# A change to a kernel

A Trainium2 kernel in raw Bass. Each change is traced through the code before it is run; then its result is given, and at the end why.

## The inputs

From the reference program:

~~~python
D_MODEL = 1024
BATCH = 1
SEQ = 2048
DEPTH = 1
GRID_W = 64
CTX_LEN = 256
D_MIX = D_MODEL
D_CONF = D_MIX // 4
D_SC = D_MIX // 4
GLA_HEADS = 4
GLA_DK = D_MIX // 4 // GLA_HEADS
GLA_DV = D_MIX // 2 // GLA_HEADS
GLA_RANK = 16
GLA_TAU = 16.0
GLA_CHUNK = 32
CONF_K = 31
SC_K = 3
N_EXPERTS = 16
EC_FACTOR = 2
D_EXPERT = D_MODEL
EPS = 1e-6
CONF_IN = 2 * D_CONF
GLA_QK = GLA_HEADS * GLA_DK
GLA_V = GLA_HEADS * GLA_DV
SC_IN = 3 * D_SC
OFF_Q = CONF_IN
OFF_K = OFF_Q + GLA_QK
OFF_V = OFF_K + GLA_QK
OFF_AF = OFF_V + GLA_V
OFF_AB = OFF_AF + GLA_RANK
OFF_R = OFF_AB + GLA_RANK
OFF_SC = OFF_R + GLA_V
D_IN = OFF_SC + SC_IN
SPLITS = [OFF_Q, OFF_K, OFF_V, OFF_AF, OFF_AB, OFF_R, OFF_SC]
kernel_name = 'hybrid_conformer_gla_shortconv_ec_moe_dit'
_drawn_inputs = setup_inputs
def setup_inputs(seed: int = 0) -> dict:
    key = jax.random.key(seed)
    ks = jax.random.split(key, 32)
    f32 = jnp.float32
    nrm = lambda k, shape, scale: jax.random.normal(k, shape, f32) * scale
    L = DEPTH
    return {
        'x': nrm(ks[0], (BATCH, SEQ, D_MODEL), 1.0),
        'c': nrm(ks[1], (BATCH, D_MODEL), 1.0),
        'ctx': nrm(ks[2], (BATCH, CTX_LEN, D_MODEL), 1.0),
        'c_ctx': nrm(ks[3], (D_MODEL,), 1.0),
        'ada_w': nrm(ks[4], (L, D_MODEL, 6 * D_MODEL), 0.5 * D_MODEL ** -0.5),
        'ada_b': nrm(ks[5], (L, 6 * D_MODEL), 0.02),
        'norm1_w': 1.0 + nrm(ks[6], (L, D_MODEL), 0.02),
        'norm2_w': 1.0 + nrm(ks[7], (L, D_MODEL), 0.02),
        'w_in': nrm(ks[8], (L, D_MODEL, D_IN), D_MODEL ** -0.5),
        'conf_dw_w': nrm(ks[9], (L, CONF_K, D_CONF), CONF_K ** -0.5),
        'conf_dw_b': nrm(ks[10], (L, D_CONF), 0.02),
        'conf_ln_w': 1.0 + nrm(ks[11], (L, D_CONF), 0.02),
        'conf_ln_b': nrm(ks[12], (L, D_CONF), 0.02),
        'gla_wa_f': nrm(ks[13], (L, GLA_RANK, GLA_QK), GLA_RANK ** -0.5),
        'gla_ba_f': nrm(ks[14], (L, GLA_QK), 0.02),
        'gla_wa_b': nrm(ks[15], (L, GLA_RANK, GLA_QK), GLA_RANK ** -0.5),
        'gla_ba_b': nrm(ks[16], (L, GLA_QK), 0.02),
        'gla_gn_w': 1.0 + nrm(ks[17], (L, GLA_V), 0.02),
        'sc_w': nrm(ks[18], (L, SC_K, D_SC), SC_K ** -0.5),
        'sc_b': nrm(ks[19], (L, D_SC), 0.02),
        'w_out': nrm(ks[20], (L, D_MIX, D_MODEL), D_MIX ** -0.5),
        'router_w': nrm(ks[21], (L, D_MODEL, N_EXPERTS), D_MODEL ** -0.5),
        'exp_w1': nrm(ks[22], (L, N_EXPERTS, D_MODEL, D_EXPERT), D_MODEL ** -0.5),
        'exp_w3': nrm(ks[23], (L, N_EXPERTS, D_MODEL, D_EXPERT), D_MODEL ** -0.5),
        'exp_w2': nrm(ks[24], (L, N_EXPERTS, D_EXPERT, D_MODEL), D_EXPERT ** -0.5),
        'final_norm_w': 1.0 + nrm(ks[25], (D_MODEL,), 0.02),
    }
def setup_inputs(seed=0):
    import zlib
    import numpy as np
    out = dict(_drawn_inputs(seed))
    spreads = {}
    factors = {'ctx': 6.679,
     'c_ctx': 8.0,
     'norm1_w': 6.098,
     'norm2_w': 23.129,
     'conf_dw_b': 64.0,
     'conf_ln_w': 200.0,
     'conf_ln_b': 200.0,
     'gla_wa_f': 3.759,
     'gla_ba_f': 64.0,
     'gla_wa_b': 2.969,
     'gla_ba_b': 64.0,
     'gla_gn_w': 64.0,
     'sc_b': 64.0,
     'final_norm_w': 22.204}
    for name, (base, spread) in spreads.items():
        noise = np.random.default_rng([zlib.crc32(name.encode()), seed]).standard_normal(out[name].shape)
        drawn = base * np.exp(spread * noise) if base else spread * noise
        out[name] = __import__('jax').numpy.asarray(drawn.astype(out[name].dtype))
    for name, factor in factors.items():
        out[name] = (out[name] * factor).astype(out[name].dtype)
    return out
~~~

## The kernel

This version passes the check below. Parts that the changes do not touch are left out, as marked.

~~~python
import math
from contextlib import ExitStack
import concourse.bass as bass
from concourse import mybir
F32 = mybir.dt.float32
F32R = mybir.dt.float32r
BF16 = mybir.dt.bfloat16
F16 = mybir.dt.float16
I32 = mybir.dt.int32
U32 = mybir.dt.uint32
ALU = mybir.AluOpType
ACT = mybir.ActivationFunctionType
AX = mybir.AxisListType
P = 128
D = 1024
KD = D // P
L = 2048
# ... lines 18 to 25 left out
HEADS = 4
# ... lines 27 to 36 left out
NB = 512
# ... lines 38 to 47 left out
    def sb(name, shape, dt=F32):
        return stack.enter_context(nc.sbuf_tensor(name, shape, dt))
# ... lines 50 to 59 left out
def rsqrt(nc, link, y, x, t):
    link(nc.vector.tensor_scalar(y.bitcast(I32), x.bitcast(I32), 1, None, ALU.logical_shift_right))
    link(nc.vector.tensor_scalar(y.bitcast(I32), y.bitcast(I32), -1.0, float(0x5F3759DF), ALU.mult, ALU.add))
    for _ in range(3):
        link(nc.vector.tensor_tensor(t, y, y, ALU.mult))
        link(nc.vector.scalar_tensor_tensor(t, t, -0.5, x, ALU.mult, ALU.mult))
        link(nc.vector.scalar_tensor_tensor(y, t, 1.5, y, ALU.add, ALU.mult))
def phase_project(nc, v, sem, block, low, top, tail):
# ... lines 68 to 144 left out
    with ExitStack() as st:
        sb, _ = alloc(nc, st)
        zbuf, acc = sb("zbuf", [P, L]), sb("acc", [P, L])
        zone = nc.sbuf_base
        kd, qd, vt = sb("kd", [P, NB]), sb("qd", [P, NB]), sb("vt", [P, NB])
# ... lines 150 to 156 stand in the diff
        fac_k, fac_q = sb("fac_k", [P, NB // P, 2]), sb("fac_q", [P, NB // P, 2])
        one = sb("one", [P, 1])
        wraw = sb("wraw", [P, KD, P])
        gap = sb("gap", [P, 8])
# ... lines 161 to 163 left out
        v.state = [nc.alloc_sbuf_tensor_at(f"state{g}", [P, NPAIR, DV], F32, offset=top + g * NPAIR * DV * 4)
# ... lines 165 to 188 left out
        S = {n: sem("b_" + n) for n in (
            "w_loaded", "w_hi_ready", "w_lo_ready", "multiplied", "act_read", "gate_ready", "z_ready", "tap_added",
            "conv_stored", "cleared", "filled", "cut", "mask_ready", "wab_loaded0", "wab_loaded1", "a_loaded",
            "k_loaded", "q_loaded", "v_loaded",
            "logits_ready", "head_exps", "head_products", "v_turned",
            "k_turned", "v_read", "k_read", "updated", "u_read", "forward_ready", "u_stored", "q4p_stored", "scores_ready",
            "early_copied", "late_copied", "masked", "outputs_ready", "o_read", "o_stored", "rows_loaded",
# ... lines 196 to 204 left out
        v.done = {"multiplied": (S["multiplied"], NU), "act_read": (S["act_read"], act_reads(NU - 1)),
                  "z_ready": (S["z_ready"], dve_reads(NU - 1)), "o_stored": (S["o_stored"], 16 * 4 * HEADS),
                  "q4p_stored": (S["q4p_stored"], 16 * 4 * HEADS), "conv_stored": (S["conv_stored"], 32),
                  "rows_stored": (S["rows_stored"], 32), "u_read": (S["u_read"], NJ), "forward_ready": (S["forward_ready"], forward_steps(NJ - 1)),
                  "a_ready": (S["head_products"], through(PRODUCTS, NJ - 1, "a")),
      "k_read": (S["k_read"], NJ), "o_read": (S["o_read"], 4 * HEADS),
                  "logits_ready": (S["logits_ready"], NJ)}
        for r in range(1, 9):
            v.done[f"area{r}"] = (S["multiplied"], LAST + r)
# ... lines 214 to 216 left out
        def wait(eng, s, value):
            if value > 0:
                eng.wait_ge(S[s], value)
# ... lines 220 to 261 left out
        def back_step(dve, g, k):
# ... lines 263 to 265 left out
            nc.vector.scalar_tensor_tensor(v.state[g][B, c, :], v.state[g][B, c + 1, :], v.pair_decay[B, g, c:c + 1],
                                           v.state[g][B, c, :], ALU.mult, ALU.add).then_inc(backward[g], 1)
        @block.sync
        def _(sp):
# ... lines 270 to 275 left out
            def gate_weights(h):
                if h >= 2:
                    sp.wait_ge(S["logits_ready"], 5 * (h - 1))
                for f, (wa, ba) in enumerate(((v.gla_wa_f, v.gla_ba_f), (v.gla_wa_b, v.gla_ba_b))):
                    d = slice(f * DK, (f + 1) * DK)
                    sp.dma_start(wab[f * RANK:(f + 1) * RANK, h % 2, d], wa[0, :, h * DK:(h + 1) * DK]
                                 ).then_inc(S[f"wab_loaded{h % 2}"], 16)
                    sp.dma_start(wab[32:33, h % 2, d], ba[0:1, h * DK:(h + 1) * DK]
                                 ).then_inc(S[f"wab_loaded{h % 2}"], 16)
            def part_loads(j):
# ... lines 286 to 292 stand in the diff
                if p == 0:
                    wait_stored(sp, max(tile_at[OFF_K + P * (h // 2)], tile_at[V_OF[h]]))
                elif p == 1:
                    wait_stored(sp, tile_at[OFF_Q + P * (h // 2)])
                wait(sp, "logits_ready", j)
                sp.dma_start(af[0:32, 0:w], v.uT[OFF_A:OFF_A + 32, o:o + w]).then_inc(S["a_loaded"], 16)
# ... lines 299 to 312 left out
            def part_stores(j):
                h, p = parts[j]
                np_ = span(j)[1] // P
                sp.wait_ge(S["u_read"], j + 1)
                sp.wait_ge(S["forward_ready"], forward_steps(j))
# ... lines 318 to 321 left out
                if lat(j):
                    sp.wait_ge(S["o_read"], lat_before(j) + 1)
# ... lines 324 to 363 left out
            sp.wait_ge(S["cleared"], 1)
# ... lines 365 to 374 left out
            for u in range(NSLOT):
# ... lines 376 to 391 left out
                if u == conv_stop[1]:
# ... lines 393 to 396 left out
                    for g in range(HEADS):
                        sp.dma_start(v.state[g][F, 1:NSTEP + 1, :], v.upd[g, F, 1:NSTEP + 1, :]).then_inc(state_loaded[g], 16)
                        sp.dma_start(v.state[g][B, 1:NPAIR, :], v.upd[g, B, 1:NPAIR, :]).then_inc(state_loaded[g], 16)
                tail.sync_ahead(sp, u - LAST)
        @block.gpsimd
        def _(pool):
# ... lines 403 to 409 left out
            def query_store(j):
                h, p = parts[j]
                if lat(j):
                    wait_products(pool, j, "q4p")
                    pool.dma_start(v.prep[h, :, (p - 1) * NB:p * NB], q4[:, :]).then_inc(S["q4p_stored"], 16)
            pool.memset(v.ident[:, :], 0.0).then_inc(S["constants_set"], 1)
            pool.memset(v.epsc[:, :], EPS).then_inc(S["constants_set"], 1)
            pool.memset(one[:, :], 1.0).then_inc(S["constants_set"], 1)
            pool.memset(swide[:, :, :], 0.0).then_inc(S["constants_set"], 1)
            pool.wait_ge(S["constants_set"], 4)
            pool.affine_select(out=v.ident[:, :], in_=v.ident[:, :], compare_op=ALU.not_equal, fill=1.0,
# ... lines 421 to 428 stand in the diff
            pool.memset(fac_q[:, :, :], 1.0).then_inc(S["filled"], 1)
            pool.memset(m_up[:, :], 1.0).then_inc(S["filled"], 1)
            pool.wait_ge(S["filled"], 5)
# ... lines 432 to 441 left out
        def _(act):
# ... lines 443 to 467 left out
            def logs(j):
# ... lines 469 to 476 left out
                nc.scalar.activation(ke[:, 0:w], ke[:, 0:w], ACT.Ln, bias=1.0).then_inc(S["head_exps"], 1)
# ... lines 478 to 483 left out
            def exps(j):
# ... lines 485 to 504 left out
                nc.scalar.activation(q1[:, :], dm[:, :], ACT.Exp, bias=lnq[:, :], scale=1.0 / TAU).then_inc(S["head_exps"], 1)
                wait_exps(act, j, "q1_decay")
                nc.scalar.activation(dm[:, :], dm[:, :], ACT.Exp, scale=-1.0 / TAU).then_inc(S["head_exps"], 1)
                nc.scalar.activation(bs[:, :], bs[:, :], ACT.Exp, bias=lnq[:, :], scale=1.0 / TAU).then_inc(S["head_exps"], 1)
            def key_rows(j):
# ... lines 510 to 512 left out
                nc.scalar.activation(ktok[:, 0:np_, :], bvk[:, 0:np_ * P], ACT.Copy).then_inc(S["k_read"], 1)
# ... lines 514 to 519 left out
            def update(j):
# ... lines 521 to 523 left out
                nc.scalar.activation(ust[B, 0:np_, :], bu[B, 0:np_ * P], ACT.Copy).then_inc(S["u_read"], 1)
            def outputs(j):
# ... lines 526 to 528 left out
                nc.scalar.activation(ost[:, :], bsf[:, :], ACT.Copy).then_inc(S["o_read"], 1)
# ... lines 530 to 534 left out
            def root(g):
                c = slice(2 * g, 2 * g + 2)
                act.wait_ge(S["squares_ready"], 2 * g + 2)
                nc.scalar.activation(msq[:, c], ssq[:, c], ACT.Ln, bias=v.epsc[:, :], scale=1.0 / D
# ... lines 539 to 551 left out
            def modulate(n):
# ... lines 553 to 556 left out
                nc.scalar.activation(hf[n % 4][:, :], tpb[n % 4][:, 0:2 * P], ACT.Identity,
                                     bias=v.shift1[:, s, k:k + 1], scale=v.scale1[:, s, k:k + 1]
# ... lines 559 to 605 left out
        def _(dve):
# ... lines 607 to 620 left out
            def deferred(d):
# ... lines 622 to 634 left out
                nc.vector.scalar_tensor_tensor(to, xb[d % 5][:, :], col, to, ALU.mult, ALU.add).then_inc(S["piece_added"], 1)
# ... lines 636 to 638 left out
            def rows():
                dve.wait_ge(S["rows_loaded"], 48)
                dve.wait_ge(S["mods_turned"], 1)
                nc.vector.tensor_tensor(m16[:, :], bsf[0:16, 0:P], a16[:, :], ALU.add).then_inc(S["rows_ready"], 1)
                nc.vector.tensor_tensor(m8, bsf[0:8, P:2 * P], a8, ALU.add).then_inc(S["rows_link"], 1)
                dve.wait_ge(S["rows_link"], 1)
                nc.vector.scalar_tensor_tensor(m8, m8, 1.0, n8, ALU.add, ALU.mult).then_inc(S["rows_ready"], 1)
            def masks(j):
# ... lines 647 to 652 left out
                nc.vector.scalar_tensor_tensor(pt[:, :, :], v.ident[:, :].unsqueeze(1).to_broadcast(wide), 1.0, pt[:, :, :],
                                               ALU.add, ALU.mult).then_inc(S["masked"], 1)
            def decays(j):
# ... lines 656 to 663 left out
                nc.vector.tensor_tensor_scan(bs[F, 0:w], begin[F, 0:w], ke[F, 0:w], 0.0, ALU.mult, ALU.add)
                nc.vector.tensor_tensor_scan(bs[B, 0:w][:, ::-1], begin[B, 0:w], ke[B, 0:w][:, ::-1], 0.0,
                                             ALU.mult, ALU.add).then_inc(S["head_products"], 1)
# ... lines 667 to 677 left out
                nc.vector.tensor_tensor(gsum[:, 0:np_], end2[:, :, 0], end2[:, :, 1], ALU.add).then_inc(S["head_products"], 1)
# ... lines 679 to 709 left out
            def forward(j):
# ... lines 711 to 716 left out
                for t in range(nf):
                    wait(dve, "forward_ready", n + t)
                    if c0 + t == 0:
                        nc.vector.tensor_copy(ust[F, 0, :], bu[F, 0:P]).then_inc(S["forward_ready"], 1)
                    else:
                        of = t - 1 if t else (1 if c0 == 2 else 3)
                        nc.vector.scalar_tensor_tensor(ust[F, t, :], ust[F, of, :], v.pair_decay[F, h, c0 + t:c0 + t + 1],
                                                       bu[F, t * P:(t + 1) * P], ALU.mult, ALU.add
                                                       ).then_inc(S["forward_ready"], 1)
            def tap(ch, k):
# ... lines 727 to 730 left out
                if k == 0:
                    dve.wait_ge(S["z_ready"], 4 * (ch + 1))
                    wait(dve, "conv_stored", 16 * ch)
                    nc.vector.tensor_scalar(acc[:, :], zbuf[:, :], wcol, v.vcol[:, R_DWB + ch:R_DWB + ch + 1],
                                            ALU.mult, ALU.add).then_inc(S["tap_added"], 1)
# ... lines 736 to 738 left out
                nc.vector.scalar_tensor_tensor(a3[:, :, lo:hi], z3[:, :, lo + s:hi + s], wcol,
                                               a3[:, :, lo:hi], ALU.mult, ALU.add).then_inc(S["tap_added"], 1)
# ... lines 741 to 754 left out
            link(nc.vector.tensor_scalar(st2, st1, 1.0, None, ALU.add))
# ... lines 756 to 773 left out
            link(nc.vector.tensor_tensor(modt, bvk[:, 0:32].rearrange("p (j s) -> p s j", s=2),
                                         v.vcol[:, R_AB:R_AB + 16].unsqueeze(1).to_broadcast([P, 2, 16]), ALU.add))
            link(nc.vector.tensor_copy(v.shift1[:, :, :], modt[:, :, 0:8]))
            nc.vector.scalar_tensor_tensor(v.scale1[:, :, :], modt[:, :, 8:16], 1.0,
                                           v.vcol[:, R_N1:R_N1 + 8].unsqueeze(1).to_broadcast([P, 2, 8]),
                                           ALU.add, ALU.mult).then_inc(S["mod_ready"], 1)
# ... lines 780 to 785 left out
            done = [0, 0]
            for u in range(NSLOT):
# ... lines 788 to 796 left out
                for ch in range(2):
                    if conv_start[ch] <= u < conv_stop[ch]:
                        upto = -(-CONF_K * (u + 1 - conv_start[ch]) // (conv_stop[ch] - conv_start[ch]))
                        for k in range(done[ch], upto):
                            tap(ch, k)
                        done[ch] = upto
# ... lines 803 to 821 left out
            assert done == [CONF_K, CONF_K]
        @block.tensor
        def _(pe):
# ... lines 825 to 877 left out
            def logits(j):
# ... lines 879 to 884 left out
                nc.tensor.matmul(zb[:, 0:w], wab[:, h % 2, :], af[:, 0:w], start=True, stop=True
# ... lines 886 to 890 left out
            def scores(j):
# ... lines 892 to 894 left out
                wait(pe, "o_read", n)
# ... lines 896 to 909 left out
            def update(j):
                pe.wait_ge(S["k_read"], j + 1)
                pe.wait_ge(S["v_read"], j + 1)
                wait(pe, "u_read", j)
                if j:
                    pe.wait_ge(S["forward_ready"], forward_steps(j - 1))
# ... lines 916 to 937 left out
            for u in range(NSLOT):
# ... lines 939 to 946 left out
                if u - 1 in begins:
# ... lines 948 to 950 left out
                    wait(pe, "k_read", j)
# ... lines 952 to 966 left out
def tail_stage(nc, v, sem, low, high):
    NBK, TILES = L // NB, NB // P
    HALF = D // 2
    NQ = 2 * NT
    def cols(t):
        return slice((t % TILES) * P, (t % TILES + 1) * P)
# ... lines 973 to 979 left out
    if True:
# ... lines 981 to 995 left out
        qp = [take(f"qp{i}", [P, NB]) for i in range(2)]
        sq, rs = [take(f"sq{i}", [P, NB]) for i in range(2)], [take(f"rs{i}", [P, NB]) for i in range(2)]
        ones = take("ones", [P, P])
        sr = [take(f"sr{i}", [P, NB]) for i in range(2)]
# ... lines 1000 to 1007 left out
        def gates_of(i):
            return (sr_first if i < HEADS else sr)[i % 2]
        def short_of(m):
            return scu_first if m < 2 else scu
        by, (bt, bl, bm, bi, bn) = v.bank[0:3], v.bank[3:8]
        S = {n: sem("d_" + n) for n in (
            "ones_set", "conv_loaded", "query_loaded0", "query_loaded1", "gate_loaded0", "gate_loaded1", "short_loaded",
            "w_loaded0", "w_loaded1", "w_hi_ready", "w_lo_ready",
            "mean_ready", "centred", "squares_ready", "squares_summed", "log_ready", "root_ready", "scaled",
            "inter_ready", "added", "gated", "silu_ready", "short_product", "short_link", "short_ready",
            "mods_loaded", "router_loaded", "x_loaded0", "x_loaded1",
            "cat_hi_ready", "cat_lo_ready", "y_ready", "y_read", "x2_ready", "row_squares", "row_log", "row_root",
# ... lines 1020 to 1025 stand in the diff
        def stages_done(eng, r):
            for s, n in v.stage_done[r]:
                eng.wait_ge(s, n)
        def wait(eng, s, value):
            if value > 0:
                eng.wait_ge(S[s], value)
# ... lines 1032 to 1034 left out
        def block_in(sp, n):
            if n >= 2:
                sp.wait_ge(S["cat_lo_ready"], TILES * (n - 1))
            if n == 1:
                sp.wait_ge(S["gated"], HEADS)
                sp.wait_ge(S["short_ready"], 2)
            wait(sp, "centred", n)
            for ch in range(2):
                sp.dma_start(cat[n % 2][:, ch, :], v.accT[ch * P:(ch + 1) * P, n * NB:(n + 1) * NB]
                             ).then_inc(S["conv_loaded"], 16)
            for h in range(HEADS):
                wait(sp, "added", HEADS * (n - 1) + h + 1)
# ... lines 1047 to 1057 stand in the diff
        def short_in(sp, m):
            n, ch = divmod(m, 2)
            wait(sp, "short_ready", m)
            lo, hi = max(0, n * NB - 1), min(L, (n + 1) * NB + 1)
            to = lo - (n * NB - 1)
            for j in range(3):
                r = OFF_SC + j * DCONF + ch * P
                sp.dma_start(short_of(m)[:, j, to:to + hi - lo], v.uT[r:r + P, LC + lo:LC + hi]
                             ).then_inc(S["short_loaded"], 16)
        def sync_ahead(sp, r):
# ... lines 1068 to 1075 stand in the diff
            if r == 4:
# ... lines 1077 to 1103 stand in the diff
                gate_in(sp, HEADS * n + 2)
                gate_in(sp, HEADS * n + 3)
            sp.wait_ge(S["recycled"], 1)
            sp.wait_ge(S["gated"], HEADS * NBK)
# ... lines 1108 to 1112 left out
        def pool_ahead(pool, r):
            if r == 0:
                done(pool, "logits_ready")
                pool.memset(ones[:, :], 1.0).then_inc(S["ones_set"], 1)
            if r in (4, 6):
                done(pool, f"area{r}")
# ... lines 1119 to 1121 left out
        def pool_body(pool):
# ... lines 1123 to 1131 left out
            done(pool, "multiplied")
# ... lines 1133 to 1151 left out
        def pe_mean(pe, n):
            pe.wait_ge(S["conv_loaded"], 32 * (n + 1))
            wait(pe, "log_ready", 5 * (n - 1) + 1)
            for ch in range(2):
                last = nc.tensor.matmul(bm[:, :], ones[:, :], cat[n % 2][:, ch, :], start=(ch == 0), stop=(ch == 1))
            last.then_inc(S["mean_ready"], 1)
        def pe_spread(pe, n):
            pe.wait_ge(S["centred"], n + 1)
            for ch in range(2):
                pe.wait_ge(S["squares_ready"], 6 * n + ch + 1)
                nc.tensor.matmul(bm[:, :], ones[:, :], sq[ch][:, :], start=(ch == 0), stop=(ch == 1)
                                 ).then_inc(S["squares_summed"], 1)
        def pe_inter(pe, i):
            n, h = divmod(i, HEADS)
            if n == 0:
# ... lines 1167 to 1182 stand in the diff
                pe_mean(pe, n)
            if k < 4:
                pe_inter(pe, HEADS * n + k)
            if k == 1:
                pe_spread(pe, n)
            if 2 <= k < 6:
# ... lines 1189 to 1198 stand in the diff
                if half == 0:
                    pe.wait_ge(S["cat_lo_ready"], t + 1)
                wait(pe, "y_read", q - 2)
                c = slice(half * HALF, (half + 1) * HALF)
# ... lines 1203 to 1208 left out
            def turn(t, b):
# ... lines 1210 to 1213 left out
                for j in range(4):
                    k = 4 * b + j
                    last = nc.tensor.transpose((bi if apart else bt)[:, j * P:(j + 1) * P],
                                               h2[t % 2][:, k * P:(k + 1) * P], v.ident[:, :])
                last.then_inc(S["turned"], 1)
            def route(t):
                pe.wait_ge(S["turn_read"], 2 * t + 2)
                if t == 0:
                    pe.wait_ge(S["router_loaded"], 16)
                wait(pe, "exp_ready", t)
                for k in range(KD):
                    last = nc.tensor.matmul(bl[:, 0:NE], h2t[:, k, :], rw[:, k, :], start=(k == 0), stop=(k == KD - 1))
# ... lines 1226 to 1233 stand in the diff
                    multiply(q)
                if q % 2 and 0 <= (q - 5) // 2 < NT:
                    route((q - 5) // 2)
# ... lines 1237 to 1240 left out
                for n, k in mixing(q):
                    pe_mix(pe, n, k)
# ... lines 1243 to 1257 left out
        def w_high(act, k):
            act.wait_ge(S[f"w_loaded{k // 4}"], 16)
            nc.scalar.activation(wo_hi[k // 4][:, k % 4, :], raw[k // 4][:, k % 4, :], ACT.Copy).then_inc(S["w_hi_ready"], 1)
        def act_square(act, n, s):
            wait(act, "squares_summed", 6 * n + s - 1)
            if s < 2:
                act.wait_ge(S["centred"], n + 1)
            else:
                act.wait_ge(S["added"], HEADS * n + s - 1)
            nc.scalar.activation(sq[s % 2][:, :], cat[n % 2][:, s, :], ACT.Square).then_inc(S["squares_ready"], 1)
        def act_root(act, n, r):
# ... lines 1269 to 1275 stand in the diff
        def act_silu(act, n):
            act.wait_ge(S["scaled"], 5 * n + 1)
            for ch in range(2):
                z = cat[n % 2][:, ch, :]
                nc.scalar.activation(z, z, ACT.Silu, bias=v.vcol[:, R_LNB + ch:R_LNB + ch + 1],
                                     scale=v.vcol[:, R_LNW + ch:R_LNW + ch + 1]).then_inc(S["silu_ready"], 1)
            nc.scalar.preload_act_table_set("natural_log_exp_and_others")
        def act_mix(act, n, k):
            if k == 1:
                act_square(act, n, 0)
                act_square(act, n, 1)
            if 2 <= k < 6:
                act_square(act, n, k)
            if 2 <= k < 7:
                act_root(act, n, k - 2)
            if k == 6:
                act_silu(act, n)
# ... lines 1293 to 1303 stand in the diff
                if t % TILES == 0:
                    n = t // TILES
                    act.wait_ge(S["gated"], HEADS * (n + 1))
                    act.wait_ge(S["silu_ready"], 2 * (n + 1))
                    act.wait_ge(S["short_ready"], 2 * (n + 1))
                nc.scalar.activation(ct_hi[t % 2][:, :, :], cat[t // TILES % 2][:, :, cols(t)], ACT.Copy
                                     ).then_inc(S["cat_hi_ready"], 1)
            def row_root(t):
# ... lines 1312 to 1316 left out
                nc.scalar.activation(lns[:, c], ssq[:, c], ACT.Ln, bias=v.epsc[:, :], scale=1.0 / D
# ... lines 1318 to 1320 left out
            def turned(t, b):
# ... lines 1322 to 1324 left out
                nc.scalar.activation(h2t[:, 4 * b:4 * b + 4, :], (bi if apart else bt)[:, :].rearrange(
                    "p (k c) -> p k c", c=P), ACT.Copy).then_inc(S["turn_read"], 1)
            def expo(t):
# ... lines 1328 to 1339 stand in the diff
                if q % 2 == 0 and 0 <= (q - 4) // 2 < NT:
                    turned((q - 4) // 2, 0)
                if q % 2 and 0 <= (q - 5) // 2 < NT:
# ... lines 1343 to 1345 left out
                for n, k in mixing(q):
                    act_mix(act, n, k)
# ... lines 1348 to 1353 left out
        def w_low(dve, k):
            dve.wait_ge(S["w_hi_ready"], k + 1)
            nc.vector.tensor_tensor(wo_lo[k // 4][:, k % 4, :], raw[k // 4][:, k % 4, :], wo_hi[k // 4][:, k % 4, :],
                                    ALU.subtract).then_inc(S["w_lo_ready"], 1)
        def dve_centre(dve, n):
            dve.wait_ge(S["mean_ready"], n + 1)
            z = cat[n % 2][:, 0:2, :]
            nc.vector.scalar_tensor_tensor(z, bm[:, :].unsqueeze(1).to_broadcast([P, 2, NB]), -1.0 / DCONF, z,
                                           ALU.mult, ALU.add).then_inc(S["centred"], 1)
        def dve_add(dve, i):
            n, h = divmod(i, HEADS)
# ... lines 1365 to 1371 stand in the diff
            nc.vector.tensor_tensor(z, z, rs[5 * n % 2][:, :].unsqueeze(1).to_broadcast([P, 2, NB]), ALU.mult
                                    ).then_inc(S["scaled"], 1)
        def dve_gate(dve, i):
            n, h = divmod(i, HEADS)
            r = 5 * n + 1 + h
            o = cat[n % 2][:, 2 + h, :]
            dve.wait_ge(S["root_ready"], r + 1)
            nc.vector.scalar_tensor_tensor(o, o, v.vcol[:, R_GN + h:R_GN + h + 1], rs[r % 2][:, :], ALU.mult, ALU.mult
                                           ).then_inc(S["scaled"], 1)
            dve.wait_ge(S["scaled"], r + 1)
            dve.wait_ge(S[f"gate_loaded{i % 2}"], 16 * (i // 2 + 1))
            nc.vector.tensor_tensor(o, o, gates_of(i)[:, :], ALU.mult).then_inc(S["gated"], 1)
# ... lines 1384 to 1388 left out
        def dve_short(dve, m):
            n, ch = divmod(m, 2)
            lo, hi = (1 if n == 0 else 0), (NB + 1 if n == NBK - 1 else NB + 2)
            z, y = short_of(m)[:, 2, :], cat[n % 2][:, 6 + ch, :]
            def w(t):
                return v.vcol[:, R_SCW + 2 * t + ch:R_SCW + 2 * t + ch + 1]
            dve.wait_ge(S["short_loaded"], 48 * (m + 1))
            if n >= 2:
                dve.wait_ge(S["cat_lo_ready"], TILES * (n - 1))
            dve_short_link(dve, nc.vector.tensor_tensor(z[:, lo:hi], z[:, lo:hi], short_of(m)[:, 1, lo:hi], ALU.mult))
            dve_short_link(dve, nc.vector.tensor_scalar(y, z[:, 1:NB + 1], w(1), v.vcol[:, R_SCB + ch:R_SCB + ch + 1],
                                               ALU.mult, ALU.add))
            dve_short_link(dve, nc.vector.scalar_tensor_tensor(y[:, lo:], z[:, lo:NB], w(0), y[:, lo:], ALU.mult, ALU.add))
            dve_short_link(dve, nc.vector.scalar_tensor_tensor(y[:, :hi - 2], z[:, 2:hi], w(2), y[:, :hi - 2],
                                                      ALU.mult, ALU.add))
            nc.vector.tensor_tensor(y, y, short_of(m)[:, 0, 1:NB + 1], ALU.mult).then_inc(S["short_ready"], 1)
        def dve_mix(dve, n, k):
            i = HEADS * n
            if k == 1:
                dve_centre(dve, n)
            if 1 <= k < 5:
                dve_add(dve, i + k - 1)
            if k == 2:
                dve_short(dve, 2 * n)
            if k == 3:
                dve_scale_conv(dve, n)
            if 4 <= k < 7:
                dve_gate(dve, i + k - 4)
            if k == 5:
                dve_short(dve, 2 * n + 1)
# ... lines 1419 to 1429 stand in the diff
                nc.vector.tensor_tensor(ct_lo[t % 2][:, :, :], cat[t // TILES % 2][:, :, cols(t)], ct_hi[t % 2][:, :, :],
                                        ALU.subtract).then_inc(S["cat_lo_ready"], 1)
            def result(q):
# ... lines 1433 to 1445 left out
                nc.vector.tensor_tensor(xt[t % 2][:, c], xt[t % 2][:, c], y, ALU.add).then_inc(S["x2_ready"], 1)
            def normal(t):
# ... lines 1448 to 1451 left out
                nc.vector.tensor_tensor(h2[t % 2][:, :], h2[t % 2][:, :], mb[:, 1, :], ALU.add).then_inc(S["h2_ready"], 1)
            def soft_max(t):
                dve.wait_ge(S["logits_ready"], t + 1)
                nc.vector.tensor_reduce(nmax[:, t:t + 1], bl[:, 0:NE], AX.X, ALU.max, negate=True
                                        ).then_inc(S["max_ready"], 1)
            def normalise(t):
                dve.wait_ge(S["exp_ready"], t + 1)
                nc.vector.reciprocal(erec[:, t:t + 1], esum[:, t:t + 1]).then_inc(S["soft_link"], 1)
# ... lines 1460 to 1470 stand in the diff
                if q % 2 == 0 and 0 <= (q - 6) // 2 < NT:
                    soft_max((q - 6) // 2)
                if q % 2 and 0 <= (q - 7) // 2 < NT:
                    normalise((q - 7) // 2)
                for n, k in mixing(q):
                    dve_mix(dve, n, k)
# ... lines 1477 to 1494 left out
def route_stage(nc, v, sem, low, high):
# ... lines 1496 to 1509 left out
    if True:
# ... lines 1511 to 1517 left out
        onesb, before, far = (take(n, [P, P], BF16, 2) for n in ("onesb", "before", "far"))
# ... lines 1519 to 1538 left out
        S = {n: sem("r_" + n) for n in (
            "apart_ready", "row_ready", "quarter_ready", "steps_made", "mask8_ready", "scan_set", "steps_set", "lanes_ready",
            "before_ready", "far_ready", "same_ready",
            "aff_turned", "aff_stored", "silu_ready", "bias_loaded", "parts_counted", "counts_summed", "thr_spread", "thr_turned",
            "masks_ready", "scans_ready", "above_ranked", "ties_ranked", "above_read", "hot_low_ready", "low_weighted",
            "tokens_placed", "hot_high_ready", "blocks_ready", "found_ready", "list_ready", "gate_ready",
# ... lines 1545 to 1616 left out
        def emit(block):
# ... lines 1618 to 1670 left out
            def _(act):
                act.wait_ge(S["lanes_ready"], 1)
                act.wait_ge(S["row_ready"], 2)
                nc.scalar.activation(pick[:, :, :], lanes[:, :, :], ACT.Abs, bias=row16[:, 0:1]
                                     ).then_inc(S["pick_far"], 1)
                act.wait_ge(S["pick_far"], 1)
                nc.scalar.activation(pick[:, :, :], pick[:, :, :], ACT.Relu, bias=1.0, scale=-1.0
# ... lines 1678 to 1687 left out
            def _(dve):
# ... lines 1689 to 1697 left out
                for i in range(ROUNDS):
                    tried = cand[:, :] if i else steps_of[:, 0, :]
                    dve.wait_ge(S["steps_made"], i + 2)
                    for j in range(3):
                        nc.vector.tensor_scalar(over[:, j, :], afft[:, :], tried[:, j + 1:j + 2].bitcast(F32), None,
                                                ALU.is_ge, ALU.add, accum_out=part_count[:, j:j + 1]
# ... lines 1704 to 1710 left out
                    if i < EXACT:
                        link(nc.vector.tensor_scalar(cand[:, :], base[:, :], inc[:, 0:1], None, ALU.add))
                    else:
                        link(nc.vector.tensor_scalar(step[:, :], inc[:, 0:1], 0.0, None, ALU.add))
# ... lines 1715 to 1724 left out
                for i, (src, cum) in enumerate(((above, cum_above), (eq, cum_eq))):
                    dve.wait_ge(S["masks_ready"], i + 1)
                    nc.vector.tensor_tensor_scan(flat(cum[:, :, :]), flat(begin[:, :, :]), flat(src[:, :, :]), 0.0,
                                                 ALU.mult, ALU.add).then_inc(S["scans_ready"], 1)
# ... lines 1729 to 1732 left out
                link(nc.vector.tensor_scalar(high16[:, :, :], token_major, HALF_WAY - (SUB - 1) / 2, None, ALU.add))
                link(nc.vector.scalar_tensor_tensor(low16[:, :, :], token_major, HALF_WAY, high16[:, :, :],
                                                    ALU.add, ALU.subtract))
# ... lines 1736 to 1756 left out
                def gate_rows(i):
                    c = slice(i * 512, (i + 1) * 512)
                    return nc.vector.tensor_tensor(v.gate2[:, c], bgate[i][:, :], bias2[:, c], ALU.add)
                gate_rows(0)
                dve.wait_ge(S["list_ready"], 1)
                for s, bank in enumerate((btok, bcnt)):
                    nc.vector.tensor_scalar(v.gidx[s][:, :], bank[:, 0:1], 0.0, None, ALU.add
# ... lines 1764 to 1783 left out
def phase_experts(nc, v, sem, block, start):
    NI, NR = 24, 4
    FD = KD
    with ExitStack() as st:
        _, ps = alloc(nc, st)
        at = [start]
        def sb(name, shape, dt=F32):
            tile = nc.alloc_sbuf_tensor_at(name, shape, dt, offset=at[0])
            at[0] += -(-math.prod(shape[1:]) * 4 // 32) * 32
            return tile
# ... lines 1794 to 1812 left out
        bt = [ps(f"ebt{i}", [P, 512]) for i in range(2)]
        by = [ps(f"eby{i}", [P, 512]) for i in range(4)]
        S = {n: sem("e_" + n) for n in (
            "w_hi_ready", "w_lo_ready", "item_multiplied", "silu_ready", "hidden_ready", "hidden_hi_ready",
            "hidden_lo_ready", "turned", "x_hi_ready", "x_lo_ready", "y_ready", "gathered0", "gathered1",
            "scattered0", "scattered1", "scatter_over", "gates_loaded0", "gates_loaded1", "scatter_index_ready",
            "pause_set", "carried", "weight_loaded", "squares_ready", "row_ready", "rows_stored", "sum_ready",
            "row_log_ready", "row_root_ready", "last_summed", "picked_ready", "picked_stored", "dve_link")}
# ... lines 1821 to 1824 left out
        def wait(eng, s, value):
            if not isinstance(value, int) or value > 0:
                eng.wait_ge(s, value)
# ... lines 1828 to 1848 left out
        if True:
# ... lines 1850 to 1867 left out
            def _(pool):
                def carry(n):
                    wait(pool, S["carried"], n)
                    pool.tensor_tensor(pause[:, 1:2], pause[:, 0:1], pause[:, 0:1], ALU.add).then_inc(S["carried"], 1)
# ... lines 1872 to 1897 left out
                def scatter(s):
                    pool.indirect_dma_start(out=v.x2d, out_offset=bass.IndirectOffsetOnAxis(ap=sidx[s][:, :], axis=0),
                                            in_=yo[s][:, :], in_offset=None, compute_op=ALU.add
# ... lines 1901 to 1922 left out
            def _(pe):
                def turn(e, j):
# ... lines 1925 to 1928 left out
                    for k in range(4):
                        last = nc.tensor.transpose(bt[j % 2][:, k * P:(k + 1) * P],
# ... lines 1931 to 1977 left out
            def _(act):
# ... lines 1979 to 1990 left out
                def tok_hi(e, j):
                    s, k0 = j // 2, 4 * (j % 2)
                    act.wait_ge(S["turned"], e * 4 + (j + 1))
                    nc.scalar.activation(xt_hi[:, k0:k0 + 4, s * P:(s + 1) * P],
                                         bt[j % 2][:, :].rearrange("p (k c) -> p k c", c=P), ACT.Copy
# ... lines 1996 to 2003 left out
                def root(first, end):
                    c = slice(first, end)
                    act.wait_ge(S["squares_ready"], end)
                    nc.scalar.activation(msq[:, c], ssq[:, c], ACT.Ln, bias=v.epsc[:, :], scale=1.0 / D
# ... lines 2008 to 2059 left out
            def _(dve):
# ... lines 2061 to 2073 left out
                def tok_lo(e, j):
                    s, k0 = j // 2, 4 * (j % 2)
                    dve.wait_ge(S["x_hi_ready"], e * 4 + (j + 1))
                    nc.vector.tensor_tensor(xt_lo[:, k0:k0 + 4, s * P:(s + 1) * P],
                                            bt[j % 2][:, :].rearrange("p (k c) -> p k c", c=P),
                                            xt_hi[:, k0:k0 + 4, s * P:(s + 1) * P], ALU.subtract).then_inc(S["x_lo_ready"], 1)
                def index(dst, e, s, signal):
                    nc.vector.tensor_scalar(dst[s][:, :], v.tok[:, :, s][:, bass.ds(e, 1)], 0.0, None, ALU.add
                                            ).then_inc(signal, 1)
                def roots(first, end):
                    c = slice(first, end)
                    dve.wait_ge(S["squares_ready"], end)
                    link(nc.vector.tensor_scalar(msq[:, c], ssq[:, c], 1.0 / D, EPS, ALU.mult, ALU.add))
# ... lines 2087 to 2095 left out
                def picked(s):
# ... lines 2097 to 2106 left out
                    nc.vector.tensor_tensor(yo[s][:, :], yo[s][:, :], xs[s][:, :], ALU.add).then_inc(S["sum_ready"], 1)
# ... lines 2108 to 2175 left out
def trunk_kernel(nc, v):
    in_use = []
    v.prep, v.intra, v.upd, v.modrows = (nc.dram_tensor(n, shape, F32, kind="Internal").ap() for n, shape in (
        ("prep", (HEADS, P, L)), ("intra", (HEADS, P, L)), ("upd", (HEADS, P, L // P + 2, DV)), ("modrows", (3 * D,))))
# ... lines 2180 to 2183 left out
    with ExitStack() as keep:
        sb, ps = alloc(nc, keep)
        v.ident = sb("ident", [P, P])
        v.epsc = sb("epsc", [P, 1])
# ... lines 2188 to 2248 left out
~~~

## The check

Each version is built for the chip and then run in the instruction-level simulator with its race detector on. The run must end, and the outputs must be finite and agree with the reference within bounds. A version can fail by a data race, a semaphore race, a deadlock, NaN or inf, wrong values, a read of memory that it has not written, or a refusal by the build. The simulator fills memory that was never written with NaN and refuses most reads of bytes that still belong to an earlier tile. The race detector takes semaphore waits and drains, with what follows from them, as order. Queue order serves between TensorE's matmuls and transposes, except in the row-tile case below; on another engine it does not order a compute instruction's write after an earlier compute instruction's read, whatever the distance. It also counts as data races, when nothing orders them, two engines on one PSUM bank and 32-partition quadrant, reads included; two matmuls from different row tiles of one tiling mode into one bank and quadrant; and two Pool instructions in which different Q7 cores both read or both write the same 16 partitions, the cores being counted from each operand's start partition. A wait on an engine's compute instruction covers its earlier compute instructions. Most reads of SBUF or PSUM bytes last written under another tensor's name are refused, padding included.

## Change 1, to the kernel above

~~~diff
--- before.py
+++ after.py
@@ -150,7 +150,7 @@
         ke, bs, dm, q1, kc, q4, kp = (sb(n, [P, NB]) for n in ("ke", "bs", "dm", "q1", "kc", "q4", "kp"))
         ktok, vtok, ust = (sb(n, [P, 4, P]) for n in ("ktok", "vtok", "ust"))
         pt, ost = sb("pt", [P, 4, P]), sb("ost", [P, NB])
-        wab, af = sb("wab", [33, 2, P]), sb("af", [33, NB])
+        wab, af = sb("wab", [P, 2, P]), sb("af", [P, NB])
         begin, m_up = sb("begin", [P, NB], BF16), sb("m_up", [P, P])
         lnq = sb("lnq", [P, 1])
         mg, gsum = sb("mg", [P, 2, NB // CH]), sb("gsum", [P, NB // P])
@@ -286,7 +286,7 @@
                 h, p = parts[j]
                 o, w = span(j)
                 if j == 0:
-                    sp.wait_ge(S["cleared"], 2)
+                    sp.wait_ge(S["cleared"], 3)
                     sp.wait_ge(S["pieces_summed"], 3)
                 if j == 1:
                     sp.wait_ge(S["rows_stored"], 32)
@@ -421,8 +421,10 @@
                                base=0, pattern=[[-1, P]], channel_multiplier=1).then_inc(S["constants_set"], 1)
             pool.memset(wab[:, :, :], 0.0).then_inc(S["cleared"], 1)
             pool.wait_ge(S["cleared"], 1)
+            pool.memset(af[:, :], 0.0).then_inc(S["cleared"], 1)
+            pool.wait_ge(S["cleared"], 2)
             pool.memset(af[32:33, :], 1.0).then_inc(S["cleared"], 1)
-            pool.wait_ge(S["cleared"], 2)
+            pool.wait_ge(S["cleared"], 3)
             pool.memset(begin[:, :], 1.0).then_inc(S["filled"], 1)
             pool.memset(lnq[:, :], -0.5 * math.log(DK)).then_inc(S["filled"], 1)
             pool.memset(fac_k[:, :, :], 1.0).then_inc(S["filled"], 1)
@@ -1020,6 +1022,12 @@
             "h2_link", "h2_ready", "x2_stored0", "x2_stored1", "h2_stored0", "h2_stored1", "turned", "turn_read",
             "logits_ready", "max_ready", "exp_ready", "soft_link", "aff_ready", "left", "recycled")}
         o_loaded = [sem(f"d_o{h}") for h in range(HEADS)]
+        def inter_bank(i):
+            return bt if i < HEADS and i % 2 else bi
+        def norm_bank(i):
+            return bl if i < HEADS and i % 2 else bn
+        def query_of(i):
+            return sr[i % 2] if i in (2, 3) else qp[i % 2]
         def done(eng, *names):
             for n in names:
                 eng.wait_ge(*v.done[n])
@@ -1047,11 +1055,13 @@
                 sp.dma_start(cat[n % 2][:, 2 + h, :], v.intra[h, :, n * NB:(n + 1) * NB]).then_inc(o_loaded[h], 16)
         def query_in(sp, i):
             n, h = divmod(i, HEADS)
-            wait(sp, "inter_ready", i - 1)
-            sp.dma_start(qp[i % 2][:, :], v.prep[h, :, n * NB:(n + 1) * NB]).then_inc(S[f"query_loaded{i % 2}"], 16)
+            wait(sp, "inter_ready", i - 1 if i >= 6 else (i - 3 if i >= 4 else 0))
+            sp.dma_start(query_of(i)[:, :], v.prep[h, :, n * NB:(n + 1) * NB]).then_inc(S[f"query_loaded{i % 2}"], 16)
         def gate_in(sp, i):
             n, h = divmod(i, HEADS)
             wait(sp, "gated", i - 1)
+            if i in (HEADS, HEADS + 1):
+                sp.wait_ge(S["inter_ready"], HEADS)
             r = OFF_R + h * DV
             sp.dma_start(gates_of(i)[:, :], v.uT[r:r + DV, LC + n * NB:LC + (n + 1) * NB]
                          ).then_inc(S[f"gate_loaded{i % 2}"], 16)
@@ -1068,8 +1078,8 @@
             if r == 2:
                 done(sp, "area2")
                 block_in(sp, 0)
-                query_in(sp, 0)
-                query_in(sp, 1)
+                for i in range(HEADS):
+                    query_in(sp, i)
                 stages_done(sp, 2)
                 gate_in(sp, 0)
                 gate_in(sp, 1)
@@ -1077,27 +1087,29 @@
                 stages_done(sp, 4)
                 short_in(sp, 0)
             if r == 5:
-                query_in(sp, 2)
                 short_in(sp, 1)
-            if r == 6:
-                query_in(sp, 3)
-            if r == 8:
+            if r == 7:
                 gate_in(sp, 2)
                 gate_in(sp, 3)
         def sync_body(sp):
             done(sp, "multiplied", "rows_stored")
+            block_in(sp, 1)
             sp.dma_start(mb[:, :, :], v.modrows.rearrange("(j n) -> j n", n=D).partition_broadcast(P)
                          ).then_inc(S["mods_loaded"], 16)
+            query_in(sp, HEADS)
+            query_in(sp, HEADS + 1)
             stages_done(sp, 8)
             sp.sem_inc(S["left"], 1)
             sp.dma_start(rw[:, :, :], v.router_w[0].rearrange("(k p) e -> p k e", p=P)).then_inc(S["router_loaded"], 16)
             for n in range(1, NBK):
-                query_in(sp, HEADS * n)
-                query_in(sp, HEADS * n + 1)
+                if n > 1:
+                    query_in(sp, HEADS * n)
+                    query_in(sp, HEADS * n + 1)
                 short_in(sp, 2 * n)
                 gate_in(sp, HEADS * n)
                 gate_in(sp, HEADS * n + 1)
-                block_in(sp, n)
+                if n > 1:
+                    block_in(sp, n)
                 query_in(sp, HEADS * n + 2)
                 short_in(sp, 2 * n + 1)
                 query_in(sp, HEADS * n + 3)
@@ -1167,16 +1179,16 @@
                 pe.wait_ge(*v.state_loaded[h])
                 pe.wait_ge(*v.backward[h])
             pe.wait_ge(S[f"query_loaded{i % 2}"], 16 * (i // 2 + 1))
-            wait(pe, "added", i)
+            wait(pe, "added", i if n else i - 1)
             for j in range(TILES):
-                last = nc.tensor.matmul(bi[:, j * P:(j + 1) * P], v.state[h][:, TILES * n + j + 1, :],
-                                        qp[i % 2][:, j * P:(j + 1) * P], start=True, stop=True)
+                last = nc.tensor.matmul(inter_bank(i)[:, j * P:(j + 1) * P], v.state[h][:, TILES * n + j + 1, :],
+                                        query_of(i)[:, j * P:(j + 1) * P], start=True, stop=True)
             last.then_inc(S["inter_ready"], 1)
         def pe_norm(pe, i):
             n, h = divmod(i, HEADS)
             pe.wait_ge(S["squares_ready"], 6 * n + 3 + h)
-            wait(pe, "log_ready", 5 * n + 1 + h if h else 5 * n)
-            nc.tensor.matmul(bn[:, :], ones[:, :], sq[h % 2][:, :], start=True, stop=True
+            wait(pe, "log_ready", (5 * n + 1 + h if h else 5 * n) if n else (h if h >= 2 else 0))
+            nc.tensor.matmul(norm_bank(i)[:, :], ones[:, :], sq[h % 2][:, :], start=True, stop=True
                              ).then_inc(S["squares_summed"], 1)
         def pe_mix(pe, n, k):
             if k == 0:
@@ -1189,10 +1201,18 @@
                 pe_norm(pe, HEADS * n + k - 2)
         def tensor_ahead(pe, r):
             if r == 3:
-                done(pe, "u_read", "forward_ready", "k_read", "o_read")
+                done(pe, "u_read", "forward_ready", "k_read", "o_read", "a_ready")
                 pe.wait_ge(S["ones_set"], 1)
-            if 3 <= r < 9:
-                pe_mix(pe, 0, r - 3)
+                pe_mean(pe, 0)
+                pe_inter(pe, 0)
+                pe_inter(pe, 1)
+            if r == 4:
+                pe_spread(pe, 0)
+                pe_inter(pe, 2)
+                pe_inter(pe, 3)
+            if r in (5, 6):
+                pe_norm(pe, 2 * (r - 5))
+                pe_norm(pe, 2 * (r - 5) + 1)
         def tensor_body(pe):
             def multiply(q):
                 t, half = divmod(q, 2)
@@ -1226,8 +1246,6 @@
                 last.then_inc(S["logits_ready"], 1)
             done(pe, "act_read", "z_ready", "a_ready")
             pe.sem_inc(S["left"], 1)
-            for k in range(6, 8):
-                pe_mix(pe, 0, k)
             n_gate = 0
             for q in range(NQ + 6):
                 if q < NQ:
@@ -1269,7 +1287,7 @@
             i = 5 * n + r
             act.wait_ge(S["squares_summed"], 6 * n + r + 2)
             wait(act, "scaled", i - 1)
-            nc.scalar.activation(rs[i % 2][:, :], (bn if r else bm)[:, :], ACT.Ln, bias=v.epsc[:, :],
+            nc.scalar.activation(rs[i % 2][:, :], (norm_bank(HEADS * n + r - 1) if r else bm)[:, :], ACT.Ln, bias=v.epsc[:, :],
                                  scale=1.0 / (DV if r else DCONF)).then_inc(S["log_ready"], 1)
             act.wait_ge(S["log_ready"], i + 1)
             nc.scalar.activation(rs[i % 2][:, :], rs[i % 2][:, :], ACT.Exp, scale=-0.5).then_inc(S["root_ready"], 1)
@@ -1293,11 +1311,27 @@
         def scalar_ahead(act, r):
             if r == 3:
                 nc.scalar.preload_act_table_set("natural_log_exp_and_others")
-            if 3 <= r < 9:
-                act_mix(act, 0, r - 3)
-            if 6 <= r < 9:
-                w_high(act, 2 * (r - 6))
-                w_high(act, 2 * (r - 6) + 1)
+            if r == 4:
+                act_square(act, 0, 0)
+                act_square(act, 0, 1)
+                w_high(act, 0)
+                w_high(act, 1)
+            if r == 5:
+                act_square(act, 0, 2)
+                act_square(act, 0, 3)
+                act_root(act, 0, 0)
+                w_high(act, 2)
+                act_silu(act, 0)
+            if r == 6:
+                act_square(act, 0, 4)
+                act_square(act, 0, 5)
+                act_root(act, 0, 1)
+                act_root(act, 0, 2)
+                w_high(act, 3)
+            if r == 7:
+                act_root(act, 0, 3)
+                act_root(act, 0, 4)
+                w_high(act, 4)
         def scalar_body(act):
             def cat_hi(t):
                 wait(act, "y_ready", 2 * (t - 1))
@@ -1328,12 +1362,11 @@
                 act.wait_ge(S["max_ready"], t + 1)
                 nc.scalar.activation(v.aff[:, t, :], bl[:, 0:NE], ACT.Exp, bias=nmax[:, t:t + 1],
                                      accum_out=esum[:, t:t + 1]).then_inc(S["exp_ready"], 1)
-            for k in range(6, 8):
-                act_mix(act, 0, k)
-                w_high(act, k)
             done(act, "multiplied")
             act.sem_inc(S["left"], 1)
             cat_hi(0)
+            for k in range(5, 8):
+                w_high(act, k)
             for q in range(NQ + 7):
                 if q % 2 == 0 and 0 <= (q - 2) // 2 < NT:
                     row_root((q - 2) // 2)
@@ -1365,7 +1398,7 @@
             dve.wait_ge(S["inter_ready"], i + 1)
             dve.wait_ge(o_loaded[h], 16 * (n + 1))
             o = cat[n % 2][:, 2 + h, :]
-            nc.vector.tensor_tensor(o, o, bi[:, :], ALU.add).then_inc(S["added"], 1)
+            nc.vector.tensor_tensor(o, o, inter_bank(i)[:, :], ALU.add).then_inc(S["added"], 1)
         def dve_scale_conv(dve, n):
             dve.wait_ge(S["root_ready"], 5 * n + 1)
             z = cat[n % 2][:, 0:2, :]
@@ -1419,11 +1452,27 @@
             if k == 6:
                 dve_gate(dve, i + 3)
         def vector_ahead(dve, r):
-            if 3 <= r < 9:
-                dve_mix(dve, 0, r - 3)
-            if 6 <= r < 9:
-                w_low(dve, 2 * (r - 6))
-                w_low(dve, 2 * (r - 6) + 1)
+            if r == 4:
+                dve_centre(dve, 0)
+                dve_add(dve, 0)
+                dve_add(dve, 1)
+            if r == 5:
+                w_low(dve, 0)
+                w_low(dve, 1)
+                dve_add(dve, 2)
+                dve_add(dve, 3)
+                dve_scale_conv(dve, 0)
+                dve_short(dve, 0)
+                w_low(dve, 2)
+            if r == 6:
+                dve_gate(dve, 0)
+                dve_gate(dve, 1)
+                dve_short(dve, 1)
+                w_low(dve, 3)
+            if r == 7:
+                dve_gate(dve, 2)
+                dve_gate(dve, 3)
+                w_low(dve, 4)
         def vector_body(dve):
             def cat_lo(t):
                 dve.wait_ge(S["cat_hi_ready"], t + 1)
@@ -1460,11 +1509,10 @@
                 dve.wait_ge(S["soft_link"], t + 1)
                 nc.vector.tensor_scalar(v.aff[:, t, :], v.aff[:, t, :], erec[:, t:t + 1], None, ALU.mult
                                         ).then_inc(S["aff_ready"], 1)
-            for k in range(6, 8):
-                dve_mix(dve, 0, k)
-                w_low(dve, k)
             dve.sem_inc(S["left"], 1)
             cat_lo(0)
+            for k in range(5, 8):
+                w_low(dve, k)
             for q in range(NQ + 8):
                 if 0 <= q - 1 < NQ:
                     result(q - 1)
~~~

### Trace

1. Hunks in order.
 - `wab`, `af`: 33 partitions become 128. Bytes per partition are unchanged.
 - `part_loads`: the wait on `cleared` goes from 2 to 3.
 - Pool: an added memset of all of `af`, then a wait at 2, the ones row, and a wait at 3.
 - Tail helpers: `inter_bank` (bt for i = 1, 3, else bi), `norm_bank` (bl for i = 1, 3, else bn), `query_of` (sr for i = 2, 3, else qp).
 - `query_in`: new wait on `inter_ready`. `gate_in`: extra wait for i = 4, 5.
 - `sync_ahead`: queries 0..3 at r=2; gates 2, 3 at r=7. `sync_body`: block 1 and queries 4, 5 hoisted.
 - `pe_inter`, `pe_norm`: relaxed waits for n = 0, banks by helper.
 - `tensor_ahead`, `scalar_ahead`, `vector_ahead`: block 0 packed into r = 3..7. `w_high`, `w_low` rearranged.
 - Bodies: block 0's leftover steps removed; weights 5..7 come after `cat_hi(0)` and `cat_lo(0)`.

2. `wab`/`af` growth. The allocator reserves a tensor's bytes on all 128 partitions, so [33, NB] to [P, NB] costs no space. Does the logits matmul's shape change? `nc.tensor.matmul(zb[:, 0:w], wab[:, h % 2, :], af[:, 0:w], ...)` now contracts over 128 partitions. Rows 33..127 of both are zero: `pool.memset(wab[:, :, :], 0.0)` covers them, and so does the new `af` memset. The DMAs write `wab` rows 0..32 and `af[0:32]`. The products are unchanged.

3. Pool order of the memsets. The wab memset makes `cleared` 1, the af memset makes it 2 after a wait at 1, and the ones row makes it 3 after a wait at 2. The ones row overlaps the af memset and is ordered by that wait. `sp.wait_ge(S["cleared"], 1)` still means wab. `part_loads(0)` waits at 3, so DMA into af[0:32] follows the memset. Does the wab/af area hold anything earlier? Both start in the same zone as before; rows 33..127 are newly written, and whether an earlier phase's tensor lies there rests on lines left out. The [33, ..] allocation reserved all partitions, and a memset over the same column bytes followed the same phase order. PE reaches af only through `a_loaded`, which follows. Closed.

4. Queries at r=2. `query_in(0..3)`: waits are `i - 1 if i >= 6 else (i - 3 if i >= 4 else 0)`, so no wait for 0..3. Targets: qp0, qp1, sr[0], sr[1]. Semaphores: `query_loaded0` for 0 and 2, `query_loaded1` for 1 and 3. PE waits `16 * (i // 2 + 1)`: 16 for i=0, 32 for i=2. Both DMAs may now be in flight on one semaphore: can the wait for 16 be met by increments of query 2? Formerly `inter_ready >= i-1` kept query 2 behind the use of query 0. Here query_in(0), (1), (2), (3) issue with nothing between. The skill's DMA page warns that two DMAs in flight sharing a semaphore let a wait at 16 pass before the first has fully landed. So `pe.wait_ge(S["query_loaded0"], 16)` in `pe_inter(0)` can be met by query 2's increments.

5. Test step 4 against other lines that order the two. Does some line make PE's wait of 16 come after both? Before `pe_inter(0)`, PE waits `u_read`, `forward_ready`, `k_read`, `o_read`, `a_ready`, `ones_set`, then conv_loaded in `pe_mean`; none reports the queries. Does the passing code already have such pairs with two DMAs on one semaphore and an intermediate wait? `conv_loaded` waits 32*(n+1) for two DMAs: total of both, safe. Its next pair (block 1) waits `centred`, hence the first wait is past. `short_loaded` waits 48*(m+1): short_in(1) waits `short_ready` 1, so it is behind. `gate_loaded{i%2}` waits gated i-1. `w_loaded0` is waited on at 16 for k//4, each with one DMA presumably. So all printed code carefully holds one partial threshold at a time; `wab_loaded{h%2}` likewise is spaced by `logits_ready`. The change breaks this for `query_loaded0` and `query_loaded1`.

6. Do the two DMAs on the SP queue count as ordered? The skill says completion is not FIFO per issuing engine, and each DMA adds 16 by up to 16 engines' increments. Both are [128, 512] loads so k = 16. On each engine the semaphore increment is strongly ordered after that engine's earlier writes, but the count of 16 can still mix engines of both. So 16 does not imply query 0 landed. The wait at 16 can be met by different increments: the definition of a semaphore race, and data on qp0 would then be unordered with the matmul.

7. Is the place also a race on data by tensor area? sr[0], sr[1] are written at r=2 after `done(sp, "area2")` and `block_in(0)`, before `stages_done(sp, 2)`. The `gates_of(0/1)` go to `sr_first`, which waits for stages_done(2). Where sr lies is in the left-out `take` lines; formerly sr[i%2] was first written by gate_in(2) at r=8, then in this diff r=7. If sr lies in a region free only at a later area, writing it at r=2 would overlap weight tiles still read. The `take` order `qp, sq, rs, ones, sr` puts sr close after qp; offsets are left out, so it cannot be decided.

8. `gate_in` 2, 3 at r=7 write `gates_of(2)`: `sr_first if i < HEADS`, i%2, so sr_first again, waiting gated 1 and 2. gate_in(4) writes sr[0]; it waits gated 3 and `inter_ready` 4, so query 2's matmul has finished. Closed.

9. Queries 4, 5: waits `inter_ready` 1 and 2, into qp0, qp1, read by inter 0 and 1. Queries 6, 7: waits 5 and 6. Query 4 and query 2 share `query_loaded0`: query 4 issues after inter_ready 1 only, while PE's wait for 32 may be pending. Order in the SP stream: `done(sp, "multiplied", "rows_stored")` and `block_in(1)`, which waits `added` 1..4, `gated` 4, precede; added 4 implies inter 4 passed. Closed.

10. PE bank use. inter 0 to bi, 1 to bt, 2 to bi with `added` >= 1, 3 to bt with `added` >= 2. `pe_inter(1)` waits `added` 0: bt must be free at r=3; `done(... "a_ready")` was added. Norm: h=0 bn, h=1 bl with no log wait, h=2 bn with `log_ready` 2, h=3 bl with 3. log 1 is the conv root, log 2 the h=0 root: right. For n=1, `pe_norm(4)` waits 5: log of h=3 has read. Closed. Spread: `sq` squares 2, 3 wait `squares_summed` 1, 2. Closed.

11. Deadlock at r = 5..6: PE pe_norm(0), (1) need squares 3, 4, which need `added` 1, 2 and `squares_summed` 1, 2 from pe_spread at r=4. norm 2 needs squares 5 and log 2. ACT in r=6 does square 4 (summed 3), square 5 (summed 4), root 1 (summed 3). PE's norm 2 needs root 1's log, after squares 5; square 5's wait is summed 4 from norm 1, already met. No cycle. ACT root 2 waits `scaled` 1, root 3 waits `scaled` 2 from dve_gate(0). Met. DVE's w_low(k) follows w_high(k). Closed.

12. Ranking. Bank, order and zero-padding checks close. What remains is the pair query 0 / query 2, and 1 / 3, on one semaphore with waits of 16 then 32 and nothing in between. It holds on every schedule as two unordered DMA increments under an intermediate wait, so the forecast is a semaphore race at `pe_inter(0)`. A possible area conflict on sr at r=2 is undecidable from what is printed.

Verdict before the run: it fails with a semaphore race (chance of passing: 8 in 100).

### Result

The version failed with a semaphore race.

~~~text
SemaphoreRace: PE (I-7886) waits for semaphore $102 d_query_loaded0 >= 16, which can be met by SP (I-659) (incremented it to 16) and also by SP (I-661) (incremented it to 32): on hardware the wait may pass after either.
~~~

## Trying a fix

Steps 4 and 6 found this: I-659 is query 0 (to 16), I-661 query 2 (to 32), and PE's I-7886 is `pe_inter(0)`. Query 3 repeats it on `query_loaded1`. Ordering each second DMA after its predecessor's full count keeps the early loads and adds no semaphore.

~~~diff
--- before.py
+++ after.py
@@ -1057,4 +1057,6 @@
             n, h = divmod(i, HEADS)
             wait(sp, "inter_ready", i - 1 if i >= 6 else (i - 3 if i >= 4 else 0))
+            if i in (2, 3):
+                sp.wait_ge(S[f"query_loaded{i % 2}"], 16)
             sp.dma_start(query_of(i)[:, :], v.prep[h, :, n * NB:(n + 1) * NB]).then_inc(S[f"query_loaded{i % 2}"], 16)
         def gate_in(sp, i):
~~~

Query 2's increments now follow the 16 that PE's wait counts, and query 3's likewise. Queries 4 and 5 already follow `gated` 4 in `block_in(1)`. SP waits only for DMAs it has issued, so no cycle arises. The remaining risk is a hidden overlap: `sr` written at r = 2, or `cat[1]` written before `stages_done(sp, 8)`, whose offsets are left out. The first run did reach I-661, which favours `sr` somewhat. Chance of passing: 77 in 100.

The patched version passed the check.

The pass confirms the cure: each early pair now has its first full count reached before the second load is issued. The patched version was not run on a chip. It keeps all four loads at r = 2 but gives up the overlap of query 0 with 2 and 1 with 3, and holds SP's later loads there. The placement of `sr` and the earlier `block_in(sp, 1)` passed only within the whole, not alone.

## Why change 1 failed

The deciding rule is on the DMA page of the Trainium skill: completion is not FIFO per issuing engine, and two DMAs in flight on one semaphore let a wait pass before the first has landed. Before the change, `wait(sp, "inter_ready", i - 1)` held query 2 until `inter_ready` 1 and query 3 until 2, after PE's waits had passed. A chip could multiply a stale `qp0`. That was not run.

The trace in hindsight. The forecast was right, and for the real cause: steps 4 and 6 decided it, and step 5 found no other line that orders the pair.

Step 7 is false in "formerly sr[i%2] was first written by gate_in(2) at r=8, then in this diff r=7". `gates_of(i)` picks `sr_first` for i below `HEADS`, so `gate_in(2)` writes `sr_first[0]`; the first gate into `sr` is `gate_in(4)`. Step 8 has it right. Step 9's "added 4 implies inter 4 passed" holds only as `inter_ready` 4: counted from 0, as in the rest of that step, `added` 4 covers inter 0 to 3, which is enough for its conclusion.

Step 7's open doubt about `sr` at r = 2 rested on left-out `take` lines; the patched version keeps that placement and passes the simulator, which settles it there only. Step 5's "presumably" on `w_loaded0` and step 3's "PE reaches af only through `a_loaded`" also rested on left-out lines. The message does not name the pair on `query_loaded1`; the patched version orders it too.

To carry over. When loads are hoisted or their issue waits dropped, list for each semaphore every DMA that can now be in flight before a partial count is waited on; unless earlier waits of the waiting engine already show the counted DMAs complete, a DMA whose increments that wait does not count must be ordered after the wait, or after the full count of the DMAs that the wait counts. Where none of these holds, give it its own semaphore, or let the wait ask for the total of both.
